# A change to a kernel

A Trainium2 kernel in raw Bass. Each change is traced through the code before it is run; then its result is given, and at the end why.

## The inputs

From the reference program:

~~~python
D_MODEL = 1024
BATCH = 1
SEQ = 256
DEPTH = 2
HEAD_DIM = 64
NSA_HEADS = 6
NSA_KV_GROUPS = 2
NSA_REP = NSA_HEADS // NSA_KV_GROUPS
N_BRANCH = 3
CMP_LEN = 32
CMP_STRIDE = 16
CMP_HIDDEN = 2 * HEAD_DIM
SEL_BLOCK = 64
SEL_TOP_N = 16
WINDOW = 512
NSA_Q_BLOCK = 32
MLA_HEADS = 5
MLA_Q_RANK = 256
MLA_KV_RANK = 128
MLA_NOPE_DIM = 64
MLA_ROPE_DIM = 32
MLA_V_DIM = 64
ATTN_Q_BLOCK = 128
RET_HEADS = 5
RET_CHUNK = 128
ROPE_THETA = 500000.0
PARTIAL_ROPE_DIM = HEAD_DIM // 4
RET_THETA = 10000.0
D_FF = 4 * D_MODEL
NORM_EPS = 1e-6
NEG_INF = -1e30
FORCE_SCORE = 1e9
NSA_Q_W = NSA_HEADS * HEAD_DIM
NSA_KV_W = NSA_KV_GROUPS * HEAD_DIM
NSA_GATE_W = NSA_HEADS * N_BRANCH
MLA_OUT_W = MLA_HEADS * MLA_V_DIM
RET_W = RET_HEADS * HEAD_DIM
MIX_WIDTH = NSA_Q_W + MLA_OUT_W + RET_W
IN_SIZES = (NSA_Q_W, NSA_KV_W, NSA_KV_W, NSA_KV_W, NSA_KV_W, NSA_KV_W, NSA_KV_W, NSA_GATE_W,
            MLA_Q_RANK, MLA_KV_RANK, MLA_ROPE_DIM, RET_W, RET_W, RET_W, RET_W)
CONV_K = 3
def setup_inputs(seed=0):
    out = dict(first_inputs(seed))
    for name, value in second_inputs(seed + 1).items():
        if name != "x":
            out[name + "_2"] = value
    return out
def setup_inputs(seed=0):
    import zlib
    import numpy as np
    out = dict(_drawn_inputs(seed))
    spreads = {}
    factors = {'cmp_pos_k': 8.0,
     'mla_q_norm': 8.0,
     'mla_kv_norm': 8.0,
     'ret_gn_gain': 6.011,
     'pool_scale_2': 3.314,
     'q_norm_w_2': 8.0,
     'k_norm_w_2': 8.0}
    for name, (base, spread) in spreads.items():
        noise = np.random.default_rng([zlib.crc32(name.encode()), seed]).standard_normal(out[name].shape)
        drawn = base * np.exp(spread * noise) if base else spread * noise
        out[name] = __import__('jax').numpy.asarray(drawn.astype(out[name].dtype))
    for name, factor in factors.items():
        out[name] = (out[name] * factor).astype(out[name].dtype)
    return out
~~~

## The kernel

This version passes the check below. Parts that the changes do not touch are left out, as marked.

~~~python
import concourse.bass as bass
from concourse import mybir
from contextlib import ExitStack
import numpy as np
F32 = mybir.dt.float32
I32 = mybir.dt.int32
F32R = mybir.dt.float32r
ALU = mybir.AluOpType
ACT = mybir.ActivationFunctionType
AX = mybir.AxisListType
P = 128
D = 1024
S = 256
TT = S // P
KC = D // P
LAYERS = 2
HD = 64
NSA_HEADS, REP, N_BRANCH = 6, 3, 3
CMP_LEN, CMP_STRIDE = 32, 16
N_CMP = (S - CMP_LEN) // CMP_STRIDE + 1
NP16 = 16
MLA_HEADS, MLA_Q, MLA_PE = 5, 96, 32
RET_HEADS = 5
D_FF1 = 4096
F1 = D_FF1 // P
ATTN_HEADS = 8
# ... lines 27 to 31 left out
GELU_C = 0.7978845608028654
# ... lines 33 to 42 left out
VS, VW, GT, RV, RG = 0, 128, 256, 274, 594
# ... lines 44 to 67 left out
    kind, j = tiles[t]
    n = 2 * j + half if isinstance(j, int) else None
    if kind in ("tm", "v"):
        return f"{kind}{j}{TT - 1}"
    if kind in ("cmpk", "cmpv"):
# ... lines 73 to 75 left out
    if kind in ("wout", "up", "gate", "mix"):
# ... lines 77 to 89 left out
HEADS1 = [("slc", h) for h in range(NSA_HEADS)] + [("win", h) for h in range(NSA_HEADS)] \
    + [("mla", h) for h in range(MLA_HEADS)]
NH1, NH2 = len(HEADS1), ATTN_HEADS
def down_steps(kf):
    out = []
    for n in range(KC):
        for k in range(kf):
            if (n * kf + k) % 8 == 7 and k < kf - 1:
# ... lines 98 to 103 stand in the diff
        out.append(u)
        if i >= 1 and UNITS1[i - 1] in ROPED1:
            out.append("rot_" + UNITS1[i - 1])
    out += ["ssq", "ssk"]
    for j in range(4):
        for t in range(TT):
# ... lines 110 to 135 stand in the diff
def order2():
    out = ["ss1"]
    for b in range(len(UNITS2) + 3):
        if b < 8:
            out.append(UNITS2[b])
        if 1 <= b < 9:
# ... lines 142 to 155 left out
class Turns:
    def __init__(self, names, full, drained):
        self.names, self.base, self.free_base = names, full, drained
        self.at = {n: i for i, n in enumerate(names)}
# ... lines 160 to 163 left out
    def bank(self, name):
        return self.turn[name] % BANKS
    def full(self, name, layer):
        return layer * self.total + (self.base + self.at[name] + 1)
# ... lines 168 to 170 left out
    def drained(self, name, layer):
        return self.free(name, layer) + 1
    def after(self, layers):
        return self.base + layers * self.total, [f + layers * u for f, u in zip(self.free_base, self.uses)]
A1 = Turns(order1(), 0, [1] * BANKS)
AF = Turns(["ssf"], *A1.after(LAYERS))
A2 = Turns(order2(), *AF.after(1))
CONSTS = {}
def _place(table, items):
    at = 0
# ... lines 181 to 192 left out
UQ, UKV, W2K, W2V = 0, 960, 1600, 1728
def constants():
    c = np.zeros((P, N_CONST), np.float32)
    def put(name, a):
        at, w = CONSTS[name]
# ... lines 198 to 235 left out
    win = np.array([[2, 8], [4, 16]])
# ... lines 237 to 239 left out
def trn_kernel(nc, consts, vec1, vec2, once, pos, xin, stream, out):
    ctx = ExitStack()
    with ctx:
        def sb(name, shape, dt=F32):
            return ctx.enter_context(nc.sbuf_tensor(name, shape, dt))
        def bank(name):
            return ctx.enter_context(nc.psum_tensor(name, [P, 512], F32))
# ... lines 247 to 262 left out
        BIG = 24 * S
        WORK = F1 * S * 2 - BIG
        region_at = nc.sbuf_base
        region = sb("region", [P, F1 * S * 2])
# ... lines 267 to 269 left out
        big = region[:, 0:BIG].rearrange("p (c s) -> p c s", s=S)
# ... lines 271 to 294 left out
        rope1 = piece(11, S)
        tokm = piece(TT, TM1)
        qm = piece(MLA_HEADS, S)
        km = piece(MLA_HEADS, S)
        vm = piece(TT, 320)
        hid = piece(2, 32)
        gel = piece(3, 64)
        kcT = piece(NP16)
        grep = piece(2, 96)
        vbd = piece(384)
        pc = piece(192)
        pcT = piece(S)
        cst12 = piece(3, 12)
        gate = piece(TT, 18)
# ... lines 309 to 341 left out
        decayed = [flat(sq_h[:, 0:4, :])[:, 640:1024], flat(big[:, 6:8, :])[:, 0:384]]
        gn_squares = flat(sq_h[:, 0:3, :])[:, 0:640]
        ada_p = [big[:, 8 + 4 * j:12 + 4 * j, :].rearrange("p c s -> p (c s)") for j in range(2)]
        sq2 = big[:, 8:16, :]
        raw = big[:, 0:16, :]
        mixed = big[:, 16:24, :].rearrange("p a s -> p (a s)").rearrange("p (t f) -> p t f", t=TT)
# ... lines 348 to 354 stand in the diff
        ps_o = bank("ps_o")
        def C(name, rows=P):
            at, w = CONSTS[name]
            return cst[0:rows, at:at + w]
        def V1(name, i=None):
            at, w = VEC1[name]
            return v1[:, at:at + w] if i is None else v1[:, at + i:at + i + 1]
        def V2(name, i=None):
            at, w = VEC2[name]
# ... lines 364 to 368 left out
        acc_full = sem("acc_full")
        acc_drained = [sem(f"acc_drained{i}") for i in range(BANKS)]
# ... lines 371 to 390 left out
        rope_ready = sem("rope_ready")
        lat_ready = sem("lat_ready")
# ... lines 393 to 395 left out
        ge = sem("ge")
        hid_ready = sem("hid_ready")
        gel_ready = sem("gel_ready")
        grep_ready = sem("grep_ready")
        km_ready = sem("km_ready")
        kcT_ready = sem("kcT_ready")
        vbd_ready = sem("vbd_ready")
        csub = sem("csub")
        cexp = sem("cexp")
        pc_ready = sem("pc_ready")
        gexp = sem("gexp")
        gate_ready = sem("gate_ready")
        rw_ready = sem("rw_ready")
# ... lines 409 to 416 left out
        o_full, o_drained = sem("o_full"), sem("o_drained")
# ... lines 418 to 436 left out
        def ret_q(hh):
            return (slice(64 * (hh % 2), 64 * (hh % 2) + 64), 5 + hh // 2) if hh < 4 else (slice(0, 64), 9)
        def ret_k(hh):
            return (slice(64 * (hh % 2), 64 * (hh % 2) + 64), 7 + hh // 2) if hh < 4 else (slice(0, 64), 10)
        def head1(i):
# ... lines 442 to 444 left out
            rows, r = q_nsa(hh)
# ... lines 446 to 467 left out
        def ro_(hh):
            return ro_all(0).rearrange("p (t f) -> p t f", t=TT)[:, :, 64 * hh:64 * hh + 64]
        def rgx_():
            return ro_all(1).rearrange("p (t f) -> p t f", t=TT)
# ... lines 472 to 510 left out
        def _(pe):
# ... lines 512 to 518 left out
            def open_acc(name):
                tn = state["turns"]
                assert tn.turn[name] == state["next"], name
                state["next"] += 1
                pe.wait_ge(acc_drained[tn.bank(name)], tn.free(name, state["layer"]))
                return acc[tn.bank(name)]
            def tile(kind, j):
                t = state["tiles"].index((kind, j))
                slot = t % RING
                n = len([u for u in range(len(state["tiles"])) if u % RING == slot])
                pe.wait_ge(got[slot], state["layer"] * (16 * n) + 16 * (state["visits"][slot] + t // RING + 1))
                return ring[:, slot, :]
# ... lines 531 to 583 left out
            def rotate(name, m, src, rows=slice(0, P)):
                a = open_acc("rot_" + name)
                pe.matmul(a[rows, 0:S], m, src, start=True, stop=True).then_inc(acc_full, 1)
            def drained(name):
                tn = state["turns"]
                pe.wait_ge(acc_drained[tn.bank(name)], tn.drained(name, state["layer"]))
            def attention(head, n, base, filler):
                L = state["layer"]
                for i in range(n + 2):
# ... lines 593 to 605 left out
                    if i >= 2:
# ... lines 607 to 609 left out
                        pe.wait_ge(o_drained, L * n + (base + j + 1))
# ... lines 611 to 615 left out
            pe.sem_inc(s_drained, 2)
            pe.sem_inc(pt_copied, 1)
            pe.sem_inc(o_drained, 1)
            hs = lambda c: (hH[:, c, :], hL[:, c, :])
            with pe.Fori(0, LAYERS) as L:
                enter(A1, L, TILES1, [0] * RING, SU1, 0)
                sum_squares("ss1", L * 8)
                def rot1(u):
                    drained(u)
# ... lines 625 to 634 left out
                a = open_acc("ssq")
                pe.matmul(a[:, 0:S], C("ones"), latsq3[:, 0, :], start=True, stop=False)
                pe.matmul(a[:, 0:S], C("ones"), latsq3[:, 1, :], start=False, stop=True).then_inc(acc_full, 1)
                pe.wait_ge(latsq, L * 3 + 3)
                a = open_acc("ssk")
# ... lines 640 to 646 stand in the diff
                    for m in range(16):
# ... lines 648 to 689 stand in the diff
                            rows = slice(64 * g, 64 * g + 64)
                            at = 48 * t + 16 * r
# ... lines 692 to 728 stand in the diff
                    for t in range(TT):
                        last = pe.transpose(a[:, t * P:(t + 1) * P], mixed[:, t, c * P:(c + 1) * P], C("ident"))
                    last.then_inc(acc_full, 1)
                for c in range(KC):
                    drained(f"mt{c}")
# ... lines 734 to 741 left out
            with pe.Fori(0, LAYERS) as L:
                enter(A2, L, TILES2, VISITS2, SU2, LO2)
                sum_squares("ss1", L * 8 + Q2)
                for b in range(len(UNITS2) + 3):
                    if b < 8:
                        project(UNITS2[b], hs, H2 if b == 0 else None)
                    if 1 <= b < 9:
                        pe.wait_ge(raw2_sq, L * 8 + b)
                        a = open_acc("ss_" + UNITS2[b - 1])
                        pe.matmul(a[:, 0:S], C("half"), sq2[:, b - 1, :], start=True, stop=True).then_inc(acc_full, 1)
# ... lines 752 to 799 left out
        def _(act):
# ... lines 801 to 812 left out
            def link(ins):
                own[0] += 1
                ins.then_inc(act_step, 1)
                act.wait_ge(act_step, own[0])
# ... lines 817 to 819 left out
            def full(tn, name, L):
                act.wait_ge(acc_full, tn.full(name, L))
                return psum_of(tn, name)
            def take(tn, name, L, dst, rows=slice(0, P), n=S, func=ACT.Copy, **kw):
                a = full(tn, name, L)
                act.activation(dst, a[rows, 0:n], func, **kw).then_inc(acc_drained[tn.bank(name)], 1)
# ... lines 826 to 867 left out
            def attention(n, base, L, extra):
                for i in range(n + 1):
                    if i < n:
                        act.wait_ge(nmax_ready, L * n + (base + i + 1))
                        act.activation(pr[:, i % 2, 0:P], sm[:, i % 2, 0:P], ACT.Exp,
                                       bias=nmax[:, i, 0:1], accum_out=psumv[:, i, 0:1])
                        act.activation(pr[:, i % 2, P:3 * P], sm[:, i % 2, P:3 * P], ACT.Exp,
                                       bias=nmax[:, i, 1:2], accum_out=psumv[:, i, 1:2]).then_inc(p_ready, 1)
                    if i >= 1:
                        act.wait_ge(pt_full, L * n + (base + i))
                        act.activation(prT[:, (i - 1) % 2, :], ps_t[:, 0:3 * P], ACT.Copy).then_inc(pt_copied, 1)
                    extra(i)
            with act.Fori(0, LAYERS) as L:
# ... lines 881 to 886 left out
                for i, u in enumerate(UNITS1):
                    take(A1, u, L, raw[:, i, :])
                    if u in ("cq0", "cq1", "ckv"):
                        k = ("cq0", "cq1", "ckv").index(u)
                        act.wait_ge(acc_drained[A1.bank(u)], A1.drained(u, L))
                        act.activation(latsq3[:, k, :], raw[:, i, :], ACT.Square).then_inc(latsq, 1)
                    feed(i + 1 + SPLIT)
                estimate(A1, "ssq", L, 0)
                estimate(A1, "ssk", L, 1)
                for j in range(4):
                    for t in range(TT):
                        take(A1, f"tm{j}{t}", L, tokm[:, t, 256 * j:256 * j + TM_W[j]], n=TM_W[j])
# ... lines 899 to 933 stand in the diff
                    ada(i)
                attention(NH1, 0, L, behind)
                ada(NH1 + 1)
                feed(24 + SPLIT)
                ada(NH1 + 2)
                for c in range(KC):
                    a = full(A1, f"mt{c}", L)
                    act.activation(hH[:, c, :], a[:, 0:S], ACT.Copy).then_inc(tH_ready, 1)
                out_and_norm(24, L * (2 * KC), A1, L)
                round_h(L * (2 * KC) + KC)
                for n in range(F1):
# ... lines 945 to 948 left out
                    act.wait_ge(acc_drained[A1.bank(f"up{n}")], A1.drained(f"up{n}", L))
# ... lines 950 to 1017 left out
        def _(dve):
            own = [0]
            def link(ins):
                own[0] += 1
                ins.then_inc(dve_step, 1)
                dve.wait_ge(dve_step, own[0])
# ... lines 1024 to 1027 left out
            TTN, TSC, STT = nc.vector.tensor_tensor, nc.vector.tensor_scalar, nc.vector.scalar_tensor_tensor
# ... lines 1029 to 1054 left out
            def full(tn, name, L):
                dve.wait_ge(acc_full, tn.full(name, L))
                return psum_of(tn, name)
# ... lines 1058 to 1098 left out
            def rope(tn, name, L, src, tab, outs, signal, rows=slice(0, P)):
                turn_of_rope[0] ^= 1
                tc, ts = tcs[:, turn_of_rope[0], :], tss[:, turn_of_rope[0], :]
                TTN(tc[rows, :], src, trig[rows, 0, tab, :], ALU.mult)
                a = full(tn, "rot_" + name, L)
                TTN(ts[rows, :], a[rows, 0:S], trig[rows, 1, tab, :], ALU.mult)\
                    .then_inc(acc_drained[tn.bank("rot_" + name)], 1)
                dve.wait_ge(acc_drained[tn.bank("rot_" + name)], tn.drained("rot_" + name, L))
                for dst, part in outs:
                    last = TTN(dst, tc[part, :], ts[part, :], ALU.add)
                last.then_inc(signal, 1)
# ... lines 1110 to 1118 left out
            with dve.Fori(0, LAYERS) as L:
# ... lines 1120 to 1161 left out
                for i, u in enumerate(UNITS1):
                    if i >= 1 and UNITS1[i - 1] in ROPED1:
                        rope1_block(UNITS1[i - 1])
                    if u == "vc":
                        dve.wait_ge(acc_drained[A1.bank(u)], A1.drained(u, L))
# ... lines 1167 to 1172 left out
                for c in range(2):
                    STT(cqn[:, c, :], raw[:, 7 + c, :], V1("qn", c), rstd[:], ALU.mult, ALU.mult).then_inc(lat_ready, 1)
                dve.wait_ge(y_ready, L * Y1 + 3)
                refine(1, None)
                STT(cqn[:, 2, :], raw[:, 9, :], V1("kvn", 0), rstd[:], ALU.mult, ALU.mult).then_inc(lat_ready, 1)
                rope1_block("r4")
# ... lines 1179 to 1243 stand in the diff
                    link(nc.vector.reciprocal(coef[:, i, :], psumv[:, i, :]))
                    if kind != "mla":
                        b = 3 * hh + (1 if kind == "slc" else 2)
                        link(TTN(coef[:, i, :].unsqueeze(2), coef[:, i, :].unsqueeze(2), gate[:, :, b:b + 1], ALU.mult))
# ... lines 1248 to 1255 stand in the diff
                            last = STT(m, o, coef[:, i, t:t + 1], m, ALU.mult, ALU.add)
                    last.then_inc(o_drained, 1)
                def ada(j):
                    t = TILES1.index(("ada", j))
                    n = len([u for u in range(T1) if u % RING == t % RING])
                    dve.wait_ge(got[t % RING], L * (16 * n) + 16 * (t // RING + 1))
                    if j >= 1:
                        dve.wait_ge(ada_dve, L * N_ADA + j)
                    STT(ada_v, ring[:, t % RING, 0:UNIT], 1.0, cb2, ALU.mult, ALU.mult, accum_out=adac[:, 2 * j:2 * j + 1])\
                        .then_inc(ada_dve, 1)
                def decay_scores(hh):
                    a = full(A1, f"rs{hh}", L)
                    w = decayed[hh % 2]
                    if hh >= 2:
                        dve.wait_ge(acc_full, A1.full(f"ro{hh - 2}", L))
                    TTN(w[:, 0:S], a[:, 0:S], decay[:, hh, :], ALU.mult)
                    TTN(w[:, S:S + P], a[:, S:S + P], decay[:, hh, 0:P], ALU.mult).then_inc(rw_ready, 1)
                    dve.wait_ge(rw_ready, L * RET_HEADS + (hh + 1))
                    dve.sem_inc(acc_drained[A1.bank(f"rs{hh}")], 1)
                o10 = ro_all(0).rearrange("p (h d) -> p h d", d=HD)
# ... lines 1276 to 1303 stand in the diff
                    if i < NH1:
# ... lines 1305 to 1313 stand in the diff
                dve.sem_inc(mixed_ready, 1)
                feed(24 + SPLIT)
                for c in range(KC):
                    dve.wait_ge(tH_ready, L * KC + (c + 1))
                    rest_of(hL[:, c, :], psum_of(A1, f"mt{c}")[:, 0:S], hH[:, c, :])\
                        .then_inc(acc_drained[A1.bank(f"mt{c}")], 1)
                for n in range(KC):
                    a = full(A1, f"wo{n}", L)
                    TTN(x[:, n, :], a[:, 0:S], x[:, n, :], ALU.add).then_inc(x_ready, 1)
                    dve.wait_ge(x_ready, L * (2 * KC) + (n + 1))
                    dve.sem_inc(acc_drained[A1.bank(f"wo{n}")], 1)
                    feed(24 + n + 1 + SPLIT)
                dve.wait_ge(ada_act, L * N_ADA + N_ADA)
                dve.wait_ge(ada_dve, L * N_ADA + N_ADA)
# ... lines 1328 to 1332 left out
                for n in range(F1):
                    dve.wait_ge(acc_drained[A1.bank(f"up{n}")], A1.drained(f"up{n}", L))
# ... lines 1335 to 1338 left out
                def evac(n):
                    a = full(A1, f"dn{n}", L)
                    TTN(x[:, n, :], a[:, 0:S], x[:, n, :], ALU.add).then_inc(x_ready, 1)
# ... lines 1342 to 1482 left out
            def link(ins):
                own[0] += 1
                ins.then_inc(pool_step, 1)
                pool.wait_ge(pool_step, own[0])
# ... lines 1487 to 1529 left out
        cols.update(kc=np.r_[384:512], vc=np.r_[512:640], ks=np.r_[640:768], kw=np.r_[896:1024],
                    cq0=np.r_[1170:1298], cq1=np.r_[1298:1426], ckv=np.r_[1426:1554], kpe=np.r_[1490:1586],
                    rqa=np.r_[1586:1714], rqb=np.r_[1714:1842], rka=np.r_[1906:2034], rkb=np.r_[2034:2162],
                    r4=np.r_[1842:1906, 2162:2226])
        tm = np.r_[768:896, 1024:1152, 1152:1170, 2226:2546, 2546:2866]
        w1k, w1v = i["cmp_w1_k"][l], i["cmp_w1_v"][l]
        for t, (kind, j) in enumerate(TILES1):
# ... lines 1537 to 1566 left out
        for t, (kind, j) in enumerate(TILES2):
# ... lines 1568 to 1632 left out
~~~

## The check

Each version is built for the chip and then run in the instruction-level simulator with its race detector on. The run must end, and the outputs must be finite and agree with the reference within bounds. A version can fail by a data race, a semaphore race, a deadlock, NaN or inf, wrong values, a read of memory that it has not written, or a refusal by the build. The simulator fills memory that was never written with NaN and refuses most reads of bytes that still belong to an earlier tile. The race detector takes semaphore waits and drains, with what follows from them, as order. Queue order serves between TensorE's matmuls and transposes, except in the row-tile case below; on another engine it does not order a compute instruction's write after an earlier compute instruction's read, whatever the distance. It also counts as data races, when nothing orders them, two engines on one PSUM bank and 32-partition quadrant, reads included; two matmuls from different row tiles of one tiling mode into one bank and quadrant; and two Pool instructions in which different Q7 cores both read or both write the same 16 partitions, the cores being counted from each operand's start partition. A wait on an engine's compute instruction covers its earlier compute instructions. Most reads of SBUF or PSUM bytes last written under another tensor's name are refused, padding included.

## Change 1, to the kernel above

~~~diff
--- before.py
+++ after.py
@@ -98,6 +98,29 @@
                 out.append(f"dn{n}.{k}")
         out.append(f"dn{n}")
     return out
+N_ADA = 24
+def ada_at(i):
+    first, steps = 6, NH1 + 2 - 6
+    if i < first:
+        return range(i // 2, (i + 1) // 2)
+    return range(3 + (N_ADA - 3) * (i - first) // steps, 3 + (N_ADA - 3) * (i + 1 - first) // steps)
+def behind1(i):
+    steps = {
+        0: ["hidk"],
+        1: ["hidv", "mq0"],
+        2: ["mq1", "rot_mq0", "mk0", "mk1"],
+        3: ["mq2", "rot_mq1", "mk2", "mk3"],
+        4: ["mq3", "rot_mq2", "mk4", "mv0", "kcc"],
+        5: ["mq4", "rot_mq3", "mv1", "vbd"],
+        6: ["rot_mq4", "cs0", "cs1"],
+        7: ["rs0"],
+        8: ["rs1", "ro0"],
+        9: ["ct", "rs2", "ro1"],
+        10: ["co0", "co1", "rs3", "ro2"],
+        11: ["rs4", "ro3"],
+        12: ["ro4"],
+    }
+    return steps.get(i, [])
 def order1():
     out = ["ss1"]
     for i, u in enumerate(UNITS1):
@@ -110,26 +133,11 @@
             out.append(f"tm{j}{t}")
             if (j, t) == (0, 0):
                 out.append("rot_r4")
-    out += ["hidk", "hidv"]
-    for h in range(MLA_HEADS):
-        out.append(f"mq{h}")
-        if h >= 1:
-            out.append(f"rot_mq{h - 1}")
-    out.append(f"rot_mq{MLA_HEADS - 1}")
-    out += [f"mk{h}" for h in range(MLA_HEADS)] + [f"mv{t}" for t in range(TT)]
-    out += ["kcc", "vbd", "cs0", "cs1", "ct", "co0", "co1"]
-    for h in range(RET_HEADS + 1):
-        if h < RET_HEADS:
-            out.append(f"rs{h}")
-        if h >= 1:
-            out.append(f"ro{h - 1}")
+    for i in range(NH1 + 2):
+        out += behind1(i)
     out += [f"mt{c}" for c in range(KC)] + [f"wo{n}" for n in range(KC)] + ["ss2"]
     out += [f"up{n}" for n in range(F1)]
     return out + down_steps(F1)
-N_ADA = 24
-def ada_at(i):
-    steps = NH1 + 2
-    return range(N_ADA * i // steps, N_ADA * (i + 1) // steps)
 def gates_at(i):
     steps = NH2 + 2
     return range(GATES * i // steps, GATES * (i + 1) // steps)
@@ -348,7 +356,7 @@
         fk = [big[:, 16 + 2 * j:18 + 2 * j, :].rearrange("p a s -> p (a s)")[:, 0:480]
               .rearrange("p (m g n) -> p m g n", m=16, g=2) for j in range(2)]
         xk = [big[:, 20 + 2 * j:22 + 2 * j, :] for j in range(2)]
-        cqn = big[:, 12:15, :]
+        cqn = big[:, 3:6, :]
         acc = [bank(f"acc{i}") for i in range(BANKS)]
         ps_s = [bank(f"ps_s{i}") for i in range(2)]
         ps_t = bank("ps_t")
@@ -640,7 +648,12 @@
                 pe.matmul(a[:, 0:S], C("ones"), latsq3[:, 2, :], start=True, stop=True).then_inc(acc_full, 1)
                 for j in range(4):
                     project_tokens("tm", j, TM_W[j])
-                for j, kind in enumerate(("k", "v")):
+                drained("tm30")
+                drained("tm31")
+                pe.wait_ge(rope_ready, L * 17 + 12)
+                uq_of = lambda tl: tl[:, UQ:UQ + 960].rearrange("p (c n) -> p c n", c=2)
+                def hidden(kind):
+                    j = ("k", "v").index(kind)
                     tl = tile("cmp" + kind, 0).rearrange("p (m n) -> p m n", m=16)
                     pe.wait_ge(f_ready, L * 2 + (j + 1))
                     a = open_acc("hid" + kind)
@@ -648,42 +661,44 @@
                         last = pe.matmul(a[:, 0:30], tl[:, m, :], fk[j][:, m, :, :].rearrange("p g n -> p (g n)"),
                                          start=m == 0, stop=m == 15)
                     last.then_inc(acc_full, 1)
-                tl = tile("small", 0)
-                uq = tl[:, UQ:UQ + 960].rearrange("p (c n) -> p c n", c=2)
-                pe.wait_ge(lat_ready, L * 3 + 2)
-                for hh in range(MLA_HEADS + 1):
-                    if hh < MLA_HEADS:
-                        a = open_acc(f"mq{hh}")
-                        for c in range(2):
-                            last = pe.matmul(a[0:96, 0:S], uq[:, c, 96 * hh:96 * hh + 96], cqn[:, c, :],
-                                             start=c == 0, stop=c == 1)
-                        last.then_inc(acc_full, 1)
-                    if hh >= 1:
-                        drained(f"mq{hh - 1}")
-                        rotate(f"mq{hh - 1}", C("rotm")[0:96, 0:96], qm[0:96, hh - 1, :], slice(0, 96))
-                pe.wait_ge(lat_ready, L * 3 + 3)
-                ukv = tl[:, UKV:UKV + 640]
-                for hh in range(MLA_HEADS):
+                def mla_queries(hh):
+                    if hh == 0:
+                        pe.wait_ge(lat_ready, L * 3 + 3)
+                    uq = uq_of(tile("small", 0))
+                    a = open_acc(f"mq{hh}")
+                    for c in range(2):
+                        last = pe.matmul(a[0:96, 0:S], uq[:, c, 96 * hh:96 * hh + 96], cqn[:, c, :],
+                                         start=c == 0, stop=c == 1)
+                    last.then_inc(acc_full, 1)
+                def mla_rotate(hh):
+                    drained(f"mq{hh}")
+                    rotate(f"mq{hh}", C("rotm")[0:96, 0:96], qm[0:96, hh, :], slice(0, 96))
+                def mla_keys(hh):
                     a = open_acc(f"mk{hh}")
-                    pe.matmul(a[0:64, 0:S], ukv[:, 128 * hh:128 * hh + 64], cqn[:, 2, :], start=True, stop=True)\
+                    at = UKV + 128 * hh
+                    pe.matmul(a[0:64, 0:S], tile("small", 0)[:, at:at + 64], cqn[:, 2, :], start=True, stop=True)\
                         .then_inc(acc_full, 1)
-                for t in range(TT):
+                def mla_values(t):
                     a = open_acc(f"mv{t}")
                     pe.matmul(a[:, 0:320], cqn[:, 2, t * P:(t + 1) * P],
-                              ukv.rearrange("p (h n) -> p h n", h=MLA_HEADS)[:, :, 64:128], start=True, stop=True)\
+                              tile("small", 0)[:, UKV:UKV + 640].rearrange("p (h n) -> p h n", h=MLA_HEADS)[:, :, 64:128],
+                              start=True, stop=True).then_inc(acc_full, 1)
+                def compressed_keys():
+                    pe.wait_ge(gel_ready, L + 1)
+                    a = open_acc("kcc")
+                    pe.matmul(a[:, 0:32], tile("small", 0)[:, W2K:W2K + 128], hid[:, 0, :], start=True, stop=True)\
                         .then_inc(acc_full, 1)
-                pe.wait_ge(gel_ready, L + 1)
-                a = open_acc("kcc")
-                pe.matmul(a[:, 0:32], tl[:, W2K:W2K + 128], hid[:, 0, :], start=True, stop=True).then_inc(acc_full, 1)
-                pe.wait_ge(grep_ready, L + 1)
-                a = open_acc("vbd")
-                for g in range(2):
-                    last = pe.matmul(a[0:96, 192 * g:192 * g + 192], grep[:, g, :], tl[:, W2V:W2V + 192],
-                                     start=True, stop=True)
-                last.then_inc(acc_full, 1)
-                pe.wait_ge(kcT_ready, L * 2 + 2)
-                pe.wait_ge(rope_ready, L * 17 + 3)
-                for g in range(2):
+                def compressed_values():
+                    pe.wait_ge(grep_ready, L + 1)
+                    tl = tile("small", 0)
+                    a = open_acc("vbd")
+                    for g in range(2):
+                        last = pe.matmul(a[0:96, 192 * g:192 * g + 192], grep[:, g, :], tl[:, W2V:W2V + 192],
+                                         start=True, stop=True)
+                    last.then_inc(acc_full, 1)
+                def compressed_scores(g):
+                    if g == 0:
+                        pe.wait_ge(kcT_ready, L * 2 + 2)
                     a = open_acc(f"cs{g}")
                     for t in range(TT):
                         for r in range(REP):
@@ -692,37 +707,54 @@
                             last = pe.matmul(a[:, at:at + 16], rope1[rows, r, t * P:(t + 1) * P], kcT[rows, :],
                                              start=True, stop=True)
                     last.then_inc(acc_full, 1)
-                pe.wait_ge(pc_ready, L + 1)
-                a = open_acc("ct")
-                for t in range(TT):
-                    last = pe.transpose(a[0:96, t * P:(t + 1) * P], pc[:, 96 * t:96 * t + 96], C("ident"))
-                last.then_inc(acc_full, 1)
-                drained("ct")
-                pe.wait_ge(vbd_ready, L + 1)
-                for t in range(TT):
+                def compressed_transposes():
+                    pe.wait_ge(pc_ready, L + 1)
+                    a = open_acc("ct")
+                    for t in range(TT):
+                        last = pe.transpose(a[0:96, t * P:(t + 1) * P], pc[:, 96 * t:96 * t + 96], C("ident"))
+                    last.then_inc(acc_full, 1)
+                def compressed_outputs(t):
+                    if t == 0:
+                        drained("ct")
+                        pe.wait_ge(vbd_ready, L + 1)
                     a = open_acc(f"co{t}")
                     pe.matmul(a[:, 0:384], pcT[0:96, t * P:(t + 1) * P], vbd[0:96, :], start=True, stop=True)\
                         .then_inc(acc_full, 1)
-                pe.wait_ge(km_ready, L + 1)
-                pe.wait_ge(rope_ready, L * 17 + 17)
-                def retention(hh):
-                    if hh < RET_HEADS:
-                        a = open_acc(f"rs{hh}")
-                        rq, iq = ret_q(hh)
-                        rk, ik = ret_k(hh)
-                        pe.matmul(a[:, 0:S], rope1[rk, ik, 0:P], rope1[rq, iq, :], start=True, stop=True)
-                        pe.matmul(a[:, S:S + P], rope1[rk, ik, P:S], rope1[rq, iq, P:S], start=True, stop=True)\
-                            .then_inc(acc_full, 1)
-                    if 1 <= hh <= RET_HEADS:
-                        j = hh - 1
-                        pe.wait_ge(rw_ready, L * RET_HEADS + (j + 1))
-                        a = open_acc(f"ro{j}")
-                        w = decayed[j % 2]
-                        v = [tokm[:, t, RV + 64 * j:RV + 64 * j + 64] for t in range(TT)]
-                        pe.matmul(a[:, 0:HD], w[:, 0:P], v[0], start=True, stop=True)
-                        pe.matmul(a[:, HD:2 * HD], w[:, P:S], v[0], start=True, stop=False)
-                        pe.matmul(a[:, HD:2 * HD], w[:, S:S + P], v[1], start=False, stop=True).then_inc(acc_full, 1)
-                attention(head1, NH1, 0, retention)
+                def retention_scores(hh):
+                    a = open_acc(f"rs{hh}")
+                    rq, iq = ret_q(hh)
+                    rk, ik = ret_k(hh)
+                    pe.matmul(a[:, 0:S], rope1[rk, ik, 0:P], rope1[rq, iq, :], start=True, stop=True)
+                    pe.matmul(a[:, S:S + P], rope1[rk, ik, P:S], rope1[rq, iq, P:S], start=True, stop=True)\
+                        .then_inc(acc_full, 1)
+                def retention_outputs(j):
+                    pe.wait_ge(rw_ready, L * RET_HEADS + (j + 1))
+                    a = open_acc(f"ro{j}")
+                    w = decayed[j % 2]
+                    v = [tokm[:, t, RV + 64 * j:RV + 64 * j + 64] for t in range(TT)]
+                    pe.matmul(a[:, 0:HD], w[:, 0:P], v[0], start=True, stop=True)
+                    pe.matmul(a[:, HD:2 * HD], w[:, P:S], v[0], start=True, stop=False)
+                    pe.matmul(a[:, HD:2 * HD], w[:, S:S + P], v[1], start=False, stop=True).then_inc(acc_full, 1)
+                def others(i):
+                    for name in behind1(i):
+                        n = int(name[-1]) if name[-1].isdigit() else None
+                        if name[:3] == "hid":
+                            hidden(name[3])
+                        elif name[:3] == "rot":
+                            mla_rotate(n)
+                        elif name == "kcc":
+                            compressed_keys()
+                        elif name == "vbd":
+                            compressed_values()
+                        elif name == "ct":
+                            compressed_transposes()
+                        else:
+                            {"mq": mla_queries, "mk": mla_keys, "mv": mla_values, "cs": compressed_scores,
+                             "co": compressed_outputs, "rs": retention_scores, "ro": retention_outputs}[name[:2]](n)
+                    if i == 2 * NSA_HEADS - 1:
+                        pe.wait_ge(km_ready, L + 1)
+                        pe.wait_ge(rope_ready, L * 17 + 17)
+                attention(head1, NH1, 0, others)
                 pe.wait_ge(mixed_ready, L + 1)
                 for c in range(KC):
                     a = open_acc(f"mt{c}")
@@ -899,35 +931,37 @@
                     feed(min(16 + 2 * (j + 1) + SPLIT, 24))
                 act.wait_ge(acc_drained[A1.bank("tm11")], A1.drained("tm11", L))
                 act.activation(gate, tokm[:, :, GT:GT + 18], ACT.Exp, scale=-1.0).then_inc(gexp, 1)
-                for j, kind in enumerate(("k", "v")):
-                    a = full(A1, "hid" + kind, L)
-                    act.activation(gel[:, 0, 30 * j:30 * j + 30], a[:, 0:30], ACT.Copy)\
-                        .then_inc(acc_drained[A1.bank("hid" + kind)], 1)
-                for hh in range(MLA_HEADS):
-                    take(A1, f"mq{hh}", L, qm[0:96, hh, :], rows=slice(0, 96))
-                for hh in range(MLA_HEADS):
-                    take(A1, f"mk{hh}", L, km[0:64, hh, :], rows=slice(0, 64))
-                for t in range(TT):
-                    take(A1, f"mv{t}", L, vm[:, t, :], n=320)
-                act.wait_ge(ge, L * 2 + 1)
-                act.activation(gel[:, 1, 0:60], gel[:, 1, 0:60], ACT.Exp, scale=-2.0 * GELU_C).then_inc(ge, 1)
-                act.wait_ge(csub, L + 1)
-                act.activation(pc[:], pc[:], ACT.Exp).then_inc(cexp, 1)
-                take(A1, "ct", L, pcT[0:96, :], rows=slice(0, 96))
-                for t in range(TT):
-                    take(A1, f"co{t}", L, mixed[:, t, 0:384], n=384)
-                act.activation(rgx_(), tokm[:, :, RG:RG + 320], ACT.Tanh, scale=0.5).then_inc(gexp, 1)
                 def ada(i):
                     for j in ada_at(i - 1) if i >= 1 else ():
                         act.wait_ge(ada_pool, L * N_ADA + (j + 1))
                         act.activation(ada_p[j % 2], ada_p[j % 2], ACT.Copy, accum_out=adac[:, 2 * j + 1:2 * j + 2])\
                             .then_inc(ada_act, 1)
                 def behind(i):
-                    if 2 <= i < RET_HEADS + 2:
-                        a = full(A1, f"ro{i - 2}", L)
-                        act.activation(ro_(i - 2), a[:, 0:2 * HD].rearrange("p (t d) -> p t d", t=TT), ACT.Copy)\
-                            .then_inc(acc_drained[A1.bank(f"ro{i - 2}")], 1)
-                    if i == 11:
+                    if i == 3:
+                        act.wait_ge(ge, L * 2 + 1)
+                        act.activation(gel[:, 1, 0:60], gel[:, 1, 0:60], ACT.Exp, scale=-2.0 * GELU_C).then_inc(ge, 1)
+                    if i == 7:
+                        act.wait_ge(csub, L + 1)
+                        act.activation(pc[:], pc[:], ACT.Exp).then_inc(cexp, 1)
+                    if i == 8:
+                        act.activation(rgx_(), tokm[:, :, RG:RG + 320], ACT.Tanh, scale=0.5).then_inc(gexp, 1)
+                    for name in behind1(i) + [n for n in behind1(i - 1) if n[:2] == "ro" and n[:3] != "rot"]:
+                        n = int(name[-1]) if name[-1].isdigit() else None
+                        if name[:3] == "hid":
+                            take(A1, name, L, gel[:, 0, 30 * (name == "hidv"):30 * (name == "hidv") + 30], n=30)
+                        elif name[:2] == "mq":
+                            take(A1, name, L, qm[0:96, n, :], rows=slice(0, 96))
+                        elif name[:2] == "mk":
+                            take(A1, name, L, km[0:64, n, :], rows=slice(0, 64))
+                        elif name[:2] == "mv":
+                            take(A1, name, L, vm[:, n, :], n=320)
+                        elif name == "ct":
+                            take(A1, name, L, pcT[0:96, :], rows=slice(0, 96))
+                        elif name[:2] == "ro" and name[:3] != "rot" and name in behind1(i - 1):
+                            a = full(A1, name, L)
+                            act.activation(ro_(n), a[:, 0:2 * HD].rearrange("p (t d) -> p t d", t=TT), ACT.Copy)\
+                                .then_inc(acc_drained[A1.bank(name)], 1)
+                    if i == 17:
                         act.wait_ge(gn_v, L + 1)
                         link(act.activation(gnst[:, 3, :], gnst[:, 2, :], ACT.Ln))
                         act.activation(gnst[:, 3, :], gnst[:, 3, :], ACT.Exp, scale=-0.5).then_inc(gn_y, 1)
@@ -1179,65 +1213,10 @@
                 shifted(vraw, 1)
                 for j in range(4):
                     feed(min(16 + 2 * (j + 1) + SPLIT, 24))
-                for kind in ("k", "v"):
-                    dve.wait_ge(acc_drained[A1.bank("hid" + kind)], A1.drained("hid" + kind, L))
-                gx, gu, gd = gel[:, 0, 0:60], gel[:, 1, 0:60], gel[:, 2, 0:60]
-                link(TTN(gu, gx, gx, ALU.mult))
-                link(TSC(gu, gu, 0.044715, 1.0, ALU.mult, ALU.add))
-                TTN(gu, gu, gx, ALU.mult).then_inc(ge, 1)
-                for hh in range(MLA_HEADS):
-                    dve.wait_ge(acc_drained[A1.bank(f"mq{hh}")], A1.drained(f"mq{hh}", L))
-                    rope(A1, f"mq{hh}", L, qm[64:96, hh, :], 1, [(qm[64:96, hh, :], slice(64, 96))], rope_ready, slice(64, 96))
-                dve.wait_ge(ge, L * 2 + 2)
-                link(TSC(gd, gu, 1.0, None, ALU.add))
-                link(nc.vector.reciprocal(gu, gd))
-                link(nc.vector.memset(hid[:, :, :], 0.0))
-                TTN(hid[:, 0, :].rearrange("p (g n) -> p g n", g=2)[:, :, 0:N_CMP],
-                    gel[:, 0, 0:30].rearrange("p (g n) -> p g n", g=2), gel[:, 1, 0:30].rearrange("p (g n) -> p g n", g=2),
-                    ALU.mult)
-                TTN(hid[:, 1, :].rearrange("p (g n) -> p g n", g=2)[:, :, 0:N_CMP],
-                    gel[:, 0, 30:60].rearrange("p (g n) -> p g n", g=2), gel[:, 1, 30:60].rearrange("p (g n) -> p g n", g=2),
-                    ALU.mult).then_inc(gel_ready, 1)
-                dve.wait_ge(gel_ready, L + 1)
-                for g in range(2):
-                    last = nc.vector.tensor_copy(grep[:, g, :].rearrange("p (h n) -> p h n", h=NSA_HEADS),
-                                                 hid[:, 1, 16 * g:16 * g + 16].unsqueeze(1).to_broadcast([P, NSA_HEADS, 16]))
-                last.then_inc(grep_ready, 1)
-                a = full(A1, "kcc", L)
-                nc.vector.tensor_copy(kcT[0:64, :], a[0:64, 0:16]).then_inc(kcT_ready, 1)
-                nc.vector.tensor_copy(kcT[64:128, :], a[64:128, 16:32]).then_inc(kcT_ready, 1)
-                dve.wait_ge(kcT_ready, L * 2 + 2)
-                dve.sem_inc(acc_drained[A1.bank("kcc")], 1)
-                a = full(A1, "vbd", L)
-                TTN(vbd[0:96, :].rearrange("p (h d) -> p h d", h=NSA_HEADS), a[0:96, 0:384].rearrange("p (h d) -> p h d", h=NSA_HEADS),
-                    C("bmask", 96).unsqueeze(2).to_broadcast([96, NSA_HEADS, HD]), ALU.mult).then_inc(vbd_ready, 1)
-                dve.wait_ge(vbd_ready, L + 1)
-                dve.sem_inc(acc_drained[A1.bank("vbd")], 1)
                 dve.wait_ge(gexp, L * 2 + 1)
                 link(TSC(gate, gate, 1.0, None, ALU.add))
                 nc.vector.reciprocal(gate, gate).then_inc(gate_ready, 1)
                 dve.wait_ge(gate_ready, L + 1)
-                split = lambda v: v.rearrange("p (t g n) -> p g t n", t=TT, g=2)
-                for g in range(2):
-                    a = full(A1, f"cs{g}", L)
-                    STT(split(pc)[:, g, :, :], a[:, 0:96].rearrange("p (t n) -> p t n", t=TT), HD ** -0.5,
-                        split(C("cmask"))[:, g, :, :], ALU.mult, ALU.add).then_inc(acc_drained[A1.bank(f"cs{g}")], 1)
-                    dve.wait_ge(acc_drained[A1.bank(f"cs{g}")], A1.drained(f"cs{g}", L))
-                pc3 = pc.rearrange("p (h n) -> p h n", n=NP16)
-                bc = lambda v: v.unsqueeze(2).to_broadcast([P, 12, NP16])
-                link(nc.vector.tensor_reduce(cst12[:, 0, :], pc3, AX.X, ALU.max))
-                TTN(pc3, pc3, bc(cst12[:, 0, :]), ALU.subtract).then_inc(csub, 1)
-                dve.wait_ge(cexp, L + 1)
-                link(TTN(pc[:], pc[:], C("ckeep"), ALU.mult))
-                link(nc.vector.tensor_reduce(cst12[:, 1, :], pc3, AX.X, ALU.add))
-                link(TSC(cst12[:, 1, :], cst12[:, 1, :], 1e-30, None, ALU.max))
-                link(nc.vector.reciprocal(cst12[:, 2, :], cst12[:, 1, :]))
-                g4 = gate.rearrange("p t (h b) -> p t h b", b=N_BRANCH)
-                link(TTN(cst12[:, 2, :].rearrange("p (t h) -> p t h", t=TT), cst12[:, 2, :].rearrange("p (t h) -> p t h", t=TT),
-                         g4[:, :, :, 0], ALU.mult))
-                TTN(pc3, pc3, bc(cst12[:, 2, :]), ALU.mult).then_inc(pc_ready, 1)
-                for t in range(TT):
-                    dve.wait_ge(acc_drained[A1.bank(f"co{t}")], A1.drained(f"co{t}", L))
                 def output(i):
                     kind, hh = HEADS1[i]
                     dve.wait_ge(p_ready, L * NH1 + (i + 1))
@@ -1248,8 +1227,9 @@
                     dve.wait_ge(o_full, L * NH1 + (i + 1))
                     for t in range(TT):
                         o = ps_o[:, 64 * t:64 * t + 64]
-                        if kind == "mla":
-                            m = mixed[:, t, 384 + 64 * hh:448 + 64 * hh]
+                        if kind != "win":
+                            m = mixed[:, t, 384 + 64 * hh:448 + 64 * hh] if kind == "mla" else \
+                                mixed[:, t, 64 * hh:64 * hh + 64]
                             last = TSC(m, o, coef[:, i, t:t + 1], None, ALU.mult)
                         else:
                             m = mixed[:, t, 64 * hh:64 * hh + 64]
@@ -1276,28 +1256,115 @@
                 s10 = gn_squares.rearrange("p (h d) -> p h d", d=HD)
                 gx_ = rgx_()
                 bg = lambda v: v.unsqueeze(2).to_broadcast([P, 10, HD])
+                def gelu_argument():
+                    for kind in ("k", "v"):
+                        dve.wait_ge(acc_drained[A1.bank("hid" + kind)], A1.drained("hid" + kind, L))
+                    gx, gu = gel[:, 0, 0:60], gel[:, 1, 0:60]
+                    link(TTN(gu, gx, gx, ALU.mult))
+                    link(TSC(gu, gu, 0.044715, 1.0, ALU.mult, ALU.add))
+                    TTN(gu, gu, gx, ALU.mult).then_inc(ge, 1)
+                def gelu():
+                    gu, gd = gel[:, 1, 0:60], gel[:, 2, 0:60]
+                    dve.wait_ge(ge, L * 2 + 2)
+                    link(TSC(gd, gu, 1.0, None, ALU.add))
+                    link(nc.vector.reciprocal(gu, gd))
+                    link(nc.vector.memset(hid[:, :, :], 0.0))
+                    for j in range(2):
+                        last = TTN(hid[:, j, :].rearrange("p (g n) -> p g n", g=2)[:, :, 0:N_CMP],
+                                   gel[:, 0, 30 * j:30 * j + 30].rearrange("p (g n) -> p g n", g=2),
+                                   gel[:, 1, 30 * j:30 * j + 30].rearrange("p (g n) -> p g n", g=2), ALU.mult)
+                    last.then_inc(gel_ready, 1)
+                    dve.wait_ge(gel_ready, L + 1)
+                    for g in range(2):
+                        last = nc.vector.tensor_copy(grep[:, g, :].rearrange("p (h n) -> p h n", h=NSA_HEADS),
+                                                     hid[:, 1, 16 * g:16 * g + 16].unsqueeze(1).to_broadcast([P, NSA_HEADS, 16]))
+                    last.then_inc(grep_ready, 1)
+                def rotate_query(hh):
+                    dve.wait_ge(acc_drained[A1.bank(f"mq{hh}")], A1.drained(f"mq{hh}", L))
+                    rope(A1, f"mq{hh}", L, qm[64:96, hh, :], 1, [(qm[64:96, hh, :], slice(64, 96))], rope_ready,
+                         slice(64, 96))
+                def take_keys():
+                    a = full(A1, "kcc", L)
+                    nc.vector.tensor_copy(kcT[0:64, :], a[0:64, 0:16]).then_inc(kcT_ready, 1)
+                    nc.vector.tensor_copy(kcT[64:128, :], a[64:128, 16:32]).then_inc(kcT_ready, 1)
+                    dve.wait_ge(kcT_ready, L * 2 + 2)
+                    dve.sem_inc(acc_drained[A1.bank("kcc")], 1)
+                def mask_values():
+                    a = full(A1, "vbd", L)
+                    TTN(vbd[0:96, :].rearrange("p (h d) -> p h d", h=NSA_HEADS),
+                        a[0:96, 0:384].rearrange("p (h d) -> p h d", h=NSA_HEADS),
+                        C("bmask", 96).unsqueeze(2).to_broadcast([96, NSA_HEADS, HD]), ALU.mult).then_inc(vbd_ready, 1)
+                    dve.wait_ge(vbd_ready, L + 1)
+                    dve.sem_inc(acc_drained[A1.bank("vbd")], 1)
+                pc3 = pc.rearrange("p (h n) -> p h n", n=NP16)
+                bc = lambda v: v.unsqueeze(2).to_broadcast([P, 12, NP16])
+                def compressed_softmax():
+                    split = lambda v: v.rearrange("p (t g n) -> p g t n", t=TT, g=2)
+                    for g in range(2):
+                        a = full(A1, f"cs{g}", L)
+                        STT(split(pc)[:, g, :, :], a[:, 0:96].rearrange("p (t n) -> p t n", t=TT), HD ** -0.5,
+                            split(C("cmask"))[:, g, :, :], ALU.mult, ALU.add).then_inc(acc_drained[A1.bank(f"cs{g}")], 1)
+                        dve.wait_ge(acc_drained[A1.bank(f"cs{g}")], A1.drained(f"cs{g}", L))
+                    link(nc.vector.tensor_reduce(cst12[:, 0, :], pc3, AX.X, ALU.max))
+                    TTN(pc3, pc3, bc(cst12[:, 0, :]), ALU.subtract).then_inc(csub, 1)
+                def compressed_weights():
+                    dve.wait_ge(cexp, L + 1)
+                    link(TTN(pc[:], pc[:], C("ckeep"), ALU.mult))
+                    link(nc.vector.tensor_reduce(cst12[:, 1, :], pc3, AX.X, ALU.add))
+                    link(TSC(cst12[:, 1, :], cst12[:, 1, :], 1e-30, None, ALU.max))
+                    link(nc.vector.reciprocal(cst12[:, 2, :], cst12[:, 1, :]))
+                    g4 = gate.rearrange("p t (h b) -> p t h b", b=N_BRANCH)
+                    link(TTN(cst12[:, 2, :].rearrange("p (t h) -> p t h", t=TT),
+                             cst12[:, 2, :].rearrange("p (t h) -> p t h", t=TT), g4[:, :, :, 0], ALU.mult))
+                    TTN(pc3, pc3, bc(cst12[:, 2, :]), ALU.mult).then_inc(pc_ready, 1)
+                def add_compressed():
+                    for t in range(TT):
+                        a = full(A1, f"co{t}", L)
+                        TTN(mixed[:, t, 0:384], a[:, 0:384], mixed[:, t, 0:384], ALU.add)\
+                            .then_inc(acc_drained[A1.bank(f"co{t}")], 1)
+                        dve.wait_ge(acc_drained[A1.bank(f"co{t}")], A1.drained(f"co{t}", L))
+                def others(i):
+                    if i == 2:
+                        gelu_argument()
+                    if 3 <= i < 3 + MLA_HEADS:
+                        rotate_query(i - 3)
+                    if i == 3:
+                        gelu()
+                    if i == 5:
+                        take_keys()
+                    if i == 6:
+                        mask_values()
+                    if i == 7:
+                        compressed_softmax()
+                    if i == 8:
+                        compressed_weights()
+                    if i == 11:
+                        add_compressed()
+                    if 7 <= i < 7 + RET_HEADS:
+                        decay_scores(i - 7)
+                    group_norm(i)
                 def group_norm(i):
-                    if i == 7:
+                    if i == 14:
                         for hh in range(RET_HEADS):
                             dve.wait_ge(acc_drained[A1.bank(f"ro{hh}")], A1.drained(f"ro{hh}", L))
                         link(nc.vector.tensor_reduce(gnst[:, 0, :], o10, AX.X, ALU.add))
                         link(TSC(gnst[:, 1, :], gnst[:, 0, :], 1.0 / HD, None, ALU.mult))
-                    elif i == 8:
+                    if i == 15:
                         link(TTN(o10, o10, bg(gnst[:, 1, :]), ALU.subtract))
                         link(TTN(s10, o10, o10, ALU.mult))
-                    elif i == 9:
+                    if i == 16:
                         link(nc.vector.tensor_reduce(gnst[:, 4, :], s10, AX.X, ALU.add))
                         TSC(gnst[:, 2, :], gnst[:, 4, :], 1.0 / HD, EPS, ALU.mult, ALU.add).then_inc(gn_v, 1)
-                    elif i == 10:
+                    if i == 12:
                         dve.wait_ge(gexp, L * 2 + 2)
                         link(STT(gx_, gx_, 1.0, tokm[:, :, RG:RG + 320], ALU.add, ALU.mult))
-                    elif i == 11:
+                    if i == 13:
                         link(TTN(gx_, gx_, V1("gn").unsqueeze(1).to_broadcast([P, TT, 320]), ALU.mult))
-                    elif i == 13:
+                    if i == 18:
                         dve.wait_ge(gn_y, L + 1)
                         refine(0, None, gnst[:, 2, :], gnst[:, 3, :], gnst[:, 4, :], gnst[:, 5, :])
                         link(TTN(o10, o10, bg(gnst[:, 5, :]), ALU.mult))
-                    elif i == 14:
+                    if i == 18:
                         link(STT(mixed[:, :, 704:1024], ro_all(0).rearrange("p (t f) -> p t f", t=TT), 0.5, gx_,
                                  ALU.mult, ALU.mult))
                 for i in range(NH1 + 2):
@@ -1305,9 +1372,7 @@
                         scores(i, NH1, 0, L, scale1(i))
                     if i >= 2:
                         output(i - 2)
-                    if i < RET_HEADS:
-                        decay_scores(i)
-                    group_norm(i)
+                    others(i)
                     for j in ada_at(i):
                         ada(j)
                 dve.wait_ge(o_drained, L * NH1 + (NH1 + 1))
~~~

### Trace

1. Hunks in diff order.
 - `ada_at` is respread and `behind1` added: names of accumulator turns per attention step i.
 - `order1` takes its middle part from `behind1`, so acc banks and turn values change.
 - `cqn` moves from `big[:, 12:15]` to `big[:, 3:6]`.
 - PE: straight-line blocks become functions run by `others(i)`; waits on `tm30`, `tm31`, `rope_ready` +12, `lat_ready` +3 and later `km_ready`, `rope_ready` +17.
 - ACT: drains of hid, mq, mk, mv, ct, ro move into `behind(i)`; `co` is no longer drained there.
 - DVE: the compressed branch moves into `others(i)`; slc heads now overwrite `mixed`; `add_compressed` adds `co` from PSUM at i=11; group norm shifts to i=12..18.

2. Turn numbering. PSUM has 8 banks; `ps_s` takes 2, `ps_t` and `ps_o` one each, which fits 4 acc banks. From hidk=0: hidv 1, mq0 2, mq1 3, rot_mq0 4, mk0 5, mk1 6, mq2 7, rot_mq1 8, ..., rot_mq4 20, cs0 21, cs1 22, rs0 23, ..., ct 26, co0 29, co1 30, rs3 31, ro2 32, rs4 33. `order1` and PE's `others` walk the same list, so the assertion in `open_acc` holds for these turns.

3. Could a bank's drain wait for PE work that comes later? rot_mq1 (turn 8, PE step 3) reuses the bank of rot_mq0 (turn 4), which DVE drains in `others(3)` by `rotate_query(0)`, after `output(1)`. `output(1)` waits for `o_full` 2, which PE sets in its own step 3. This closes if PE calls the filler after the output matmuls, and blocks if before. The call stands in lines left out, so it carries no finding. rs4 (33) reuses co0 (29), drained in DVE `others(11)`: same form.

4. Gelu chain: DVE step 2 raises `ge` to 1, ACT `behind(3)` waits `L * 2 + 1` and raises it to 2, DVE step 3 `gelu` waits 2 and raises `gel_ready` and `grep_ready`. PE's kcc in step 4 and vbd in step 5 wait for these. DVE takes kcc at 5 and vbd at 6. No backward edge here.

5. Softmax chain: cs0 and cs1 at PE 6; DVE 7 raises `csub`; ACT `behind(7)` does the Exp and raises `cexp`; DVE 8 raises `pc_ready`; PE 9 does ct; ACT `behind(9)` drains ct; PE 10 does co0 and co1. Each step follows its producer. `gate` is made before attention. `gexp` reaches 2 at ACT 8 and DVE reads it at 12.

6. Does `cqn` at `big[:, 3:6]` overwrite something live? `raw` is `big[:, 0:16]`. Rows 7, 8 and 9 hold the latents, so the three `STT` writes do not overlap their own sources. `ada_p` covers 8:16 and `decayed[1]` covers 6:8, so the move avoids both. Whether `vraw`, used after the `cqn` writes, aliases row 4, and where `ro_all` lies, is in lines left out. If `ro_all(1)` overlaps, its Tanh at ACT 8 comes after ACT took mv1 at step 5, whose `acc_full` covers the earlier PE reads. No finding.

7. Does `mixed` (`big[:, 16:24]`) overwrite `fk` too soon? `output(0)` at DVE 2 writes columns 0:64, in the bytes of `fk[0]`. It waits `o_full` for head 0, which PE raises in step 2, after hidk and hidv of fillers 0 and 1. A wait on a PE matmul covers its earlier matmuls. `f_ready` at 2 was waited for in hidv, so its producer signals are included. Closed by `dve.wait_ge(o_full, L * NH1 + (i + 1))`.

8. Accumulation order in `mixed`. slc head hh is stored by `TSC` in outputs 0..5 (DVE 2..7); win head hh accumulates in outputs 6..11 (DVE 8..13). For output 6 against output 0, many `link` waits on `dve_step` stand between and cover the earlier store. After the slc stores the values add up in any order, so adding `co` at 11 is arithmetically sound.

9. Is `add_compressed` ordered after the `output` just before it? At i=11 DVE runs `output(9)`: kind win, hh = 3. It executes `last = STT(m, o, coef[:, i, t:t + 1], m, ALU.mult, ALU.add)` on `mixed[:, t, 192:256]` for t=0 and 1, then `last.then_inc(o_drained, 1)`. No wait on `o_drained` follows in `output`. Then `others(11)` goes straight to `add_compressed`: `full(A1, "co0", L)`, then `TTN(mixed[:, t, 0:384], a[:, 0:384], mixed[:, t, 0:384], ALU.add)`. Columns 192:256 of t=0 are read and written by both instructions.

10. Can the wait inside `full` supply the order indirectly? It waits `acc_full` for co0, which PE issues in filler 10. In step 10 PE waits `o_drained` at `L * n + (base + j + 1)` with j=8: 9, of which 1 is the seed, so only outputs 0..7 are implied. co0's own waits are `drained("ct")`, `vbd_ready` and the bank of ro0 (turn 25), drained by ACT at 9. `output(9)` needs the head 9 matmul of PE step 11, after co0's step, so co0 cannot depend on it. The links inside `output(9)` (reciprocal, gate product) precede its two `STT`s and cover nothing after themselves.

11. Does VectorE's queue order serve instead? The Trainium skill's page on VectorE states that the DRAIN does not make a same-engine read-after-write safe, and names a semaphore as a cure. The check also says queue order on such an engine does not order a write after an earlier read, and the `STT` reads columns that the `TTN` writes. So t=0 has an unordered write-after-read and read-after-write. For t=1 the wait on `acc_drained` of co0's bank, raised by the t=0 `TTN`, covers both `STT`s.

12. Remaining places. After `add_compressed`, the wait on co1's drain orders `output(10)`. `decay_scores` at 7..11 keeps its `rw_ready` waits; `decayed[0]` is reused at hh=2 after `acc_full` of ro0. In `group_norm`, steps 12 to 18 use `link`, and at i=18 the gain product is linked before the final `STT`. ACT's `behind(17)` makes `gn_y` from `gn_v` of DVE 16, and DVE reads it at 18. `rotate_query` ends in signals that PE waits for before the MLA heads.

13. Weighing: the filler position could yield a hang, but the printed lines do not show one. The overlap of the `STT` at t=0 of `output(9)` and the first `TTN` of `add_compressed` is in the printed lines, in the first layer, on every schedule that reaches i=11. The forecast is a data race on `mixed[:, 0, 192:256]` in SBUF.

Verdict before the run: it fails with a data race (chance of passing: 7 in 100).

### Result

The version failed with a data race.

~~~text
RaceCondition: Single-core race (core 0)
READ(region) without proper synchronization with prior op WRITE(region) which is DVE instruction #259, but this READ is only synchronized with DVE instructions through #258.
Prior Instruction I-11791 : DVE TensorScalarPtr wait:S[o_full]>=R[DVE_tmp_11592] out=[dt.float32@region_set+4288:[[16384, 128], [1, 64]]] in=[dt.float32@ps_o_set:[[512, 128], [1, 64]], dt.float32@coef_set+18:[[34, 128], [1, 1]], dt.float32@region_set+4288:[[16384, 128], [1, 64]]] op0=AluOpType.mult reverse0=False op1=AluOpType.add reverse1=False apply_transpose=False is_tensor_scalar_addr=False is_scalar_tensor_tensor=True is_tensor_tensor_scan=False negate_second_output=False 
Current Instruction I-11796 : DVE TensorTensor wait:S[acc_full]>=R[DVE_tmp_11793] out=[dt.float32@region_set+4096:[[16384, 128], [1, 384]]] in=[dt.float32@acc0_set:[[512, 128], [1, 384]], dt.float32@region_set+4096:[[16384, 128], [1, 384]]] op=AluOpType.add  update:S[acc_drained0]++1
~~~

## Trying a fix

Step 9 found this: I-11791, DVE #259, is the t=0 `STT` of `output(9)` at region offset 4288; I-11796 is `add_compressed`'s first `TTN`, covering 4096 to 4479. DVE needs a wait on `o_drained` for output 9: nine earlier outputs, itself and PE's seed make 11.

~~~diff
--- before.py
+++ after.py
@@ -1319,4 +1319,5 @@
                     TTN(pc3, pc3, bc(cst12[:, 2, :]), ALU.mult).then_inc(pc_ready, 1)
                 def add_compressed():
+                    dve.wait_ge(o_drained, L * NH1 + 11)
                     for t in range(TT):
                         a = full(A1, f"co{t}", L)
~~~

The increment sits on the t=1 `STT`, so waiting for it also covers the t=0 one. `output(9)` has been issued by then and `output(10)` increments only after the wait, so neither a deadlock nor a semaphore race follows. The run reached step 11, which speaks against a block at step 3. Remaining risk: faults after this point, such as the move of `cqn` over a row that `vraw` may use, or values in the second layer. Chance of passing: 82 in 100.

The patched version passed the check.

The pass confirms `dve.wait_ge(o_drained, L * NH1 + 11)` and, in the simulator, the rest of the change, `cqn` at its new rows and the second layer included; the patched version was not run on a chip. It cures the fault and keeps every part of the change. It gives up only the overlap of `output(9)`'s tail with the first addition.

## Why change 1 failed

The deciding rule is the check's: a dependency between two DVE instructions needs a wait or a drain, or what follows from one.

Before the change, ACT copied `co` into `mixed` and DVE waited for those drains before any output.

For a chip the matter is open. The Trainium skill's VectorE page measured stale same-engine reads without a semaphore, but says one intervening DVE op removes them, and the t=1 `STT` stands between.

The trace in hindsight. Steps 8 to 11 decided it, naming the very pair in the message; 10's count (9 minus the seed, outputs 0 to 7) recounts correctly.

Step 7 is false in part: output 0 writes "in the bytes of `fk[0]`" holds for t=0 only; t=1 starts at `big` row 20, inside `xk[0]`.

Step 12's "steps 12 to 18 use `link`" is false at 17, which has no branch. Its "gain product" at 18 is misnamed: the product linked there is with `gnst[:, 5, :]`, and the gain `V1("gn")` is applied at 13.

Step 1 is false in one item: the drains of ro do not move into `behind(i)`; they stood there before the change, at steps 2 to 6, and only their steps change.

Step 11 left out that page's remark on one intervening DVE op, so its case for the chip is weaker than worded.

Steps 2, 3 and 6 rested on left-out lines (bank count, filler call, `vraw`). The failing run reached the first addition of co0 without a hang, and the patched version's pass settles these doubts for the simulator.

To carry over. When, off TensorE, a contribution to a buffer moves from before a loop into one of its trips, check that the earlier reads and stores of the same bytes, that trip's own included, are ordered before it by a wait or a drain, or by what follows from one; a wait on another engine's instruction covers them only if that instruction is itself ordered after them.
